# A change to a kernel

A Trainium2 kernel in raw Bass. Each change is traced through the code before it is run; then its result is given, and at the end why.

## The inputs

From the reference program:

~~~python
D_MODEL = 1024
BATCH = 1
SEQ = 256
DEPTH = 1
PLE_DIM = 256
D_POOL = 512
POOL_WINDOWS = (2, 4, 8, 16)
N_POOL_GROUPS = len(POOL_WINDOWS)
POOL_GROUP = D_POOL // N_POOL_GROUPS
D_ATTN = D_MODEL - D_POOL
N_HEADS = 8
HEAD_DIM = D_ATTN // N_HEADS
MOBA_BLOCK = 256
MOBA_TOPK = 3
Q_CHUNK = 32
NUM_BUCKETS = 32
MAX_DISTANCE = 128
D_FF = 2816
CONV_WIDTH = 3
EPS = 1e-6
D_IN = D_POOL + 3 * D_ATTN
DEPTH_2 = 2
CONV_WIDTH_2 = 512
CONV_K = 3
SWA_HEADS = 8
SWA_KV_HEADS = 2
SWA_HEAD_DIM = 64
WINDOW = 128
SWA_BLOCK = 128
GLA_HEADS = 4
GLA_DK = 64
GLA_DV = 128
GLA_GATE_RANK = 16
GLA_GATE_TAU = 16.0
GLA_CHUNK = 64
MLA_HEADS = 4
MLA_Q_RANK = 256
MLA_KV_RANK = 128
MLA_NOPE = 64
MLA_ROPE = 32
MLA_V = 128
MLA_BLOCK = 128
ROPE_THETA = 10000.0
D_FF_2 = ((-(-8 * D_MODEL // 3) + 255) // 256) * 256
ALPHA = (2.0 * DEPTH_2) ** 0.25
BETA = (8.0 * DEPTH_2) ** -0.25
LN_EPS = 1e-5
RMS_EPS = 1e-6
N_EVEN = (DEPTH_2 + 1) // 2
N_ODD = DEPTH_2 // 2
EVEN_IN = sum(EVEN_SPLITS)
def setup_inputs(seed=0):
    out = dict(first_inputs(seed))
    for name, value in second_inputs(seed + 1).items():
        if name != "x":
            out[name + "_2"] = value
    return out
def setup_inputs(seed=0):
    import zlib
    import numpy as np
    out = dict(_drawn_inputs(seed))
    spreads = {}
    factors = {'conv_b': 3.52,
     'ev_sinks_2': 8.0,
     'od_gla_w_gate_2': 3.902,
     'od_gla_b_gate_2': 8.0,
     'od_gla_norm_g_2': 8.0,
     'od_mla_q_norm_g_2': 8.0,
     'od_mla_kv_norm_g_2': 8.0}
    for name, (base, spread) in spreads.items():
        noise = np.random.default_rng([zlib.crc32(name.encode()), seed]).standard_normal(out[name].shape)
        drawn = base * np.exp(spread * noise) if base else spread * noise
        out[name] = __import__('jax').numpy.asarray(drawn.astype(out[name].dtype))
    for name, factor in factors.items():
        out[name] = (out[name] * factor).astype(out[name].dtype)
    return out
~~~

## The kernel

This version passes the check below. Parts that the changes do not touch are left out, as marked.

~~~python
from contextlib import ExitStack
import math
import numpy as np
import concourse.bass as bass
from concourse import mybir
F32 = mybir.dt.float32
F32R = mybir.dt.float32r
U8 = mybir.dt.uint8
ALU = mybir.AluOpType
ACT = mybir.ActivationFunctionType
AX_X = mybir.AxisListType.X
P = 128
SEQ = 256
D = 1024
NCH = D // P
# ... lines 16 to 23 left out
MLA_H, MLA_QK = 4, 96
NEG = -1e30
UNIT = 1024
SLOTS = 6
# ... lines 28 to 47 left out
LEVELS = (0, 1, 2, 4, 8, 16, 32, 64)
class Cursor:
    def __init__(self):
        self.n, self.turn, self.per = 0, None, 0
    def at(self, more=0):
# ... lines 53 to 59 left out
class Chain:
    def __init__(self, eng, sem):
        self.eng, self.sem, self.count = eng, sem, Cursor()
    def done(self, ins):
        self.count.n += 1
        return ins.then_inc(self.sem, 1)
    def settle(self):
        self.eng.wait_ge(self.sem, self.count.at())
def build(nc, d, out):
    with ExitStack() as ctx:
# ... lines 70 to 82 left out
        sq = sb("sq", [P, NCH, SEQ])
        proj = sb("proj", [P, 16, SEQ])
# ... lines 85 to 90 left out
        bias = sb("bias", [P, HEADS, 384])
        logit = sb("logit", [P, 2, 384])
        probT = sb("probT", [P, 2, 384])
        stat = sb("stat", [P, 2, 8])
        work = sb("work", [P, 17, SEQ])
        vec = sb("vec", [P, N_VEC])
        ident = sb("ident", [P, P])
        flip = sb("flip", [P, P])
        mean_w = sb("mean_w", [P, 3, P])
        wpool = sb("wpool", [P, 4, P])
        w_gate = sb("w_gate", [16, 256])
        rel = sb("rel", [BUCKETS + 1, HEADS])
        invc = sb("invc", [P, 4, 16])
        masks = sb("masks", [P, 2, 384])
        rope = sb("rope", [P, SEQ])
        gmask = sb("gmask", [P, len(LEVELS), P], U8)
        scan0 = sb("scan0", [P, SEQ])
        pt = sb("pt", [P, 2, SEQ])
        ps = ctx.enter_context(nc.psum_tensor("ps", [P, 8, 512], F32))
        scratch = nc.dram_tensor("bias_rows", (HEADS, 384), F32, kind="Internal")
        gmask_f = proj[:, 12:16, :].rearrange("p a b -> p (a b)").rearrange("p (l k) -> p l k", l=len(LEVELS))
        skew = y
        strip = work[0:BUCKETS + 1, 15:17, 0:192]
        table = work[0:HEADS, 13:15, 0:192]
        pads = work[:, 0:13, :].rearrange("p a b -> p (a b)")[:, 0:12 * (16 + SEQ)] \
            .rearrange("p (k c t) -> p k c t", k=3, c=4)
        u_pad, pad_b, pad_c = pads[:, 0], pads[:, 1], pads[:, 2]
        h_hi, h_lo = mix_hi[:, 0:2, :], mix_lo[:, 0:2, :]
        p_hi, p_lo = mix_hi[:, 2:4, :], mix_lo[:, 2:4, :]
        h_fp, gate, conv, gate_n = (proj[:, i:i + 2, :] for i in (0, 2, 4, 6))
        flat = work[:, :, :].rearrange("p a b -> p (a b)")
        att = flat[:, 0:1024].rearrange("p (a b) -> p a b", a=2)
# ... lines 123 to 129 stand in the diff
        mk = wide[:, 1024:2048].rearrange("p (h t) -> p h t", h=4)
        mv = wide[:, 2048:3072].rearrange("p (t n) -> p t n", t=2)
        swa_k = y[:, 0, :]
        gla_o = proj[:, 12:16, :].rearrange("p (a c) t -> p a (c t)", a=2)
        names = """vec_loaded consts_loaded late_loaded pool_const table_ready table_copied table_stored skew_loaded
            flip_done bias_copied split_hi_done split_done units_done sq_ready sq_summed mean_done stat_done var_ready tok_rinv_ready spread_done
            x_ready norm_hi operand_ready acc_free z_ready centred evac
            pooled pool_mixed mix_ready scores_done logits_done shift_ready probs_done probs_scaled
            probT_done probT_copied heads_done conv_done gate_act h_ready scaled
            p_hi_done p_split sig_done gate_z gate_zb softplus_done decay_ready decay_exp decayed
            level_done level_kept cross_kept gla_out gla_sq gla_copied
            mla_sq mla_normed rinv_ready mla_hi mla_split rope_done mla_evac
            act_step dve_step result_ready acc_done pool_step gate_summed rinv_copied out_stored""".split()
        S = {n: sem(n) for n in names}
        raw_loaded = [sem(f"raw_loaded_{s}") for s in range(SLOTS)]
        EV_IN, EV_EVEN, EV_ODD = 0, 14, 14 + 19
        x_loaded = [sem(f"x_loaded_{i}") for i in range(4)]
        POOL_CONSTS = 8
        level_bank = (0, 2, 6, 0, 2, 6, 6, 0)
        STATISTICS = (2, 2, 2, 2, 2, 2, 4, 8, 2, 2)
        def bank(b, a=0, n=512):
            return ps[:, b, a:a + n]
        def chunk(b, c):
            return ps[:, b, c * SEQ:c * SEQ + SEQ]
        def acc(c):
            return chunk(c // 2, c % 2)
        def pair(t, i):
            return t[:, 2 * i:2 * i + 2, :]
        def bank2(b):
            return ps[:, b, :].rearrange("p (c t) -> p c t", c=2)
        def vcol(name, c, n=1):
            at = VEC[name] + c
            return vec[:, at:at + n]
        def fp(ap):
            return ap.bitcast(F32)
        def over(ap, n):
            return ap.unsqueeze(1).to_broadcast([ap.shape[0], n, ap.shape[1]])
        def halves(t, m):
            v = t.rearrange("p (g r) -> p g r", r=2 * m)
            return v[:, :, 0:m], v[:, :, m:2 * m]
# ... lines 170 to 174 left out
        def _(sp):
# ... lines 176 to 183 left out
            with sp.Fori(1, rounds) as r:
                at = [sp.snap(r * SLOTS + s) for s in range(SLOTS)]
                for s in range(SLOTS):
                    sp.wait_ge(S["split_done"], r * SLOTS + (s - SLOTS + 1))
                    sp.dma_start(raw[:, s, :], d["stream"][bass.ds(at[s], 1)].rearrange("a p n -> p (a n)")
# ... lines 189 to 196 left out
        consts = [("rel", rel[:]), ("strip", strip), ("ident", ident[:]), ("flip", flip[:]), ("invc", invc[:])]
        late_consts = [("wpool", wpool[:]), ("masks", masks[:]), ("p", pt[:]), ("rope", rope[:]), ("gmask", gmask_f),
                       ("scan0", scan0[:]), ("w_gate", w_gate[:])]
        @block.gpsimd
        def _(pool):
            def inverse_root(i):
                n = STATISTICS[i]
                pool.wait_ge(S["var_ready"], i + 1)
                m = pool.tensor_tensor(tok_rinv[:, 0:n], tok_var[:, 0:n], minus_half[:, 0:n], ALU.pow)
                if i == 2:
                    m.then_inc(S["pool_step"], 1)
                    pool.wait_ge(S["pool_step"], 1)
                    m = pool.tensor_copy(tok_ffn[:], tok_rinv[:, 0:2])
                if i == 3:
                    m.then_inc(S["pool_step"], 1)
                    pool.wait_ge(S["pool_step"], 2)
                    m = pool.tensor_tensor(tok_rinv[:, 0:2], tok_rinv[:, 0:2], tok_ffn[:], ALU.mult)
                m.then_inc(S["tok_rinv_ready"], 1)
            pool.memset(mean_w[:, 0, :], 1.0 / D).then_inc(S["pool_const"], 1)
            pool.memset(mean_w[:, 1, :], 1.0 / 256).then_inc(S["pool_const"], 1)
            pool.memset(mean_w[:, 2, :], 1.0 / 128).then_inc(S["pool_const"], 1)
            pool.memset(minus_half[:], -0.5).then_inc(S["pool_const"], 1)
            pool.memset(pad_b[:, :, 0:16], 0.0).then_inc(S["pool_const"], 1)
            pool.memset(pad_c[:, :, 0:16], 0.0).then_inc(S["pool_const"], 1)
            pool.memset(u_pad[:, :, 0:16], 0.0).then_inc(S["pool_const"], 1)
            inverse_root(0)
            pool.wait_ge(S["table_copied"], 1)
            pool.dma_start(scratch.ap().rearrange("h (a b) -> h a b", a=2), table).then_inc(S["table_stored"], 16)
            pool.wait_ge(S["table_stored"], 16)
            pool.dma_start(skew[:], bass.AP(scratch, 0, [[1, P], [384, HEADS], [1, SEQ]])
                           ).then_inc(S["skew_loaded"], 16)
            pool.wait_ge(S["late_loaded"], 16 * len(late_consts))
# ... lines 229 to 234 stand in the diff
                if i > 2:
                    pool.wait_ge(S["decay_exp"], i - 2)
                m, g = LEVELS[min(i, 7)], gdd[:, i % 2, :]
                bl, br = halves(gb, m)
                dl, dr = halves(g, m)
                ref = bl[:, :, m - 1:m].to_broadcast(list(bl.shape))
                b, dd = quarters(gb), quarters(g)
                if i < 7:
                    pool.tensor_tensor(dl, ref, bl, ALU.subtract).then_inc(S["pool_step"], 1)
                    pool.tensor_tensor(dr, br, ref, ALU.subtract).then_inc(S["decay_ready"], 1)
                elif i == 7:
                    pool.tensor_tensor(dl, ref, bl, ALU.subtract).then_inc(S["pool_step"], 1)
                    pool.tensor_copy(dr, br).then_inc(S["decay_ready"], 1)
# ... lines 248 to 254 stand in the diff
                                       ).then_inc(S["pool_step"], 1)
                    pool.tensor_copy(dd[2], b[2]).then_inc(S["pool_step"], 1)
                    pool.tensor_tensor(dd[3], b[3], b[2][:, :, 63:64].to_broadcast(list(b[0].shape)), ALU.add
                                       ).then_inc(S["decay_ready"], 1)
                if i == inverse_root_at:
                    inverse_root(6)
            for i in range(7, len(STATISTICS)):
                inverse_root(i)
        @block.tensor
        def _(pe):
            unit, sq_count, hidden, head_count = Cursor(), Cursor(), Cursor(), Cursor()
            def take():
                pe.wait_ge(S["split_done"], unit.at(1))
                return unit.n % SLOTS
            def given(last):
                last.then_inc(S["units_done"], 1)
                unit.n += 1
            def three(o, wh, wl, xh, xl, start, stop, **kw):
                pe.matmul(o, wh, xh, start=start, stop=False, **kw)
                pe.matmul(o, wh, xl, start=False, stop=False, **kw)
                return pe.matmul(o, wl, xh, start=False, stop=stop, **kw)
            def first_chunks(o, p, operand):
                slots = (unit.n % SLOTS, (unit.n + 1) % SLOTS)
                for part in (((0,), (1,)) if operand == 0 else ((0, 1),)):
                    pe.wait_ge(S["split_done"], unit.at(part[-1] + 1))
                    for k in range(NCH):
                        if k % 2 == 0:
                            pe.wait_ge(S["norm_hi"], 4 * operand + k // 2 + 1)
                        w = slice(k * P, k * P + P)
                        for i in part:
                            s, dst = slots[i], (o, p)[i]
                            pe.matmul(dst, w_hi[:, s, w], op_hi[:, k, :], start=k == 0, stop=False)
                            pe.matmul(dst, w_lo[:, s, w], op_hi[:, k, :], start=False, stop=False)
                for k in range(NCH):
                    if k % 2 == 0:
                        pe.wait_ge(S["operand_ready"], 4 * operand + k // 2 + 1)
                    w = slice(k * P, k * P + P)
                    m = [pe.matmul(dst, w_hi[:, s, w], op_lo[:, k, :], start=False, stop=k == NCH - 1)
                         for dst, s in zip((o, p), slots)]
                for last in m:
                    given(last)
            def out_chunk(o):
                s = take()
                for k in range(NCH):
                    w = slice(k * P, k * P + P)
                    m = three(o, w_hi[:, s, w], w_lo[:, s, w], op_hi[:, k, :], op_lo[:, k, :], k == 0, k == NCH - 1)
                given(m)
            def in_chunk(xh, xl, first, last, by_bank=True, half=None):
                s = take()
                for c in range(NCH) if half is None else range(4 * half, 4 * half + 4):
                    w = slice(c * P, c * P + P)
# ... lines 306 to 311 left out
            def token_unit(n, xh, xl, k0, kn, last, s=None, col=0, banks=(4, 5)):
                s = take()
                for k in range(kn):
                    w = slice(k * n, k * n + n)
                    for t in range(2):
                        tok = slice(t * P, t * P + P)
                        o = bank(banks[t], 0, n)
# ... lines 319 to 323 left out
            def mean_over_features(b, src):
                for piece in range(1, 4):
                    z_seen[0] += 1
                    pe.wait_ge(S["z_ready"], z_seen[0])
                    for c in (2 * piece, 2 * piece + 1):
                        z = sq[:, c - 2, :] if piece == 1 else src[:, c, :]
# ... lines 330 to 340 left out
            def square_mean(b):
                def src(c):
# ... lines 343 to 345 left out
                    return sq[:, c, :]
                token_means(b, [(0, 0, [lambda c=c: src(c) for c in (0, 1, 4)])])
            sums = [0]
            def spread(places):
                spreads[0] += 1
                pe.wait_ge(S["tok_rinv_ready"], spreads[0])
                for i, (col, b, at) in enumerate(places):
                    m = pe.matmul(bank(b, at, P), tok_rinv[:, col:col + 1].to_broadcast([P, P]), ident[:],
# ... lines 354 to 392 left out
            def attention(n, q, k, v, o, fillers, mixed, between={}):
                h0 = head_count.n
                fillers = [[c if isinstance(c, tuple) else (c, None) for c in f] for f in fillers]
                order = [c for f in fillers for c, _ in f]
# ... lines 397 to 399 left out
                def scores(h):
# ... lines 401 to 403 left out
                    pe.matmul(bank(b, 0, P), q(h)[:, 0:P], k(h)[:, 0:P], start=True, stop=True)
                    pe.matmul(bank(b, P, SEQ), q(h)[:, P:SEQ], k(h), start=True, stop=True
                              ).then_inc(S["scores_done"], 1)
                def turn(h):
# ... lines 408 to 411 left out
                    for j in range(3):
                        m = pe.transpose(bank(6, j * P, P), logit[:, g % 2, j * P:j * P + P], ident[:])
# ... lines 414 to 439 left out
            def bias_tile(h):
# ... lines 441 to 444 left out
                pe.matmul(bank(h % 4, 0, P), flip[:], skew[:, h, P:SEQ], start=True, stop=True)
                pe.matmul(bank(h % 4, P, SEQ), flip[:], skew[:, h, :], start=True, stop=True
# ... lines 447 to 469 left out
            for g in range(4):
                m = pe.matmul(chunk(6 + g // 2, g % 2), wpool[:, g, :], proj[:, g, :], start=True, stop=True)
            m.then_inc(S["pool_mixed"], 1)
            pe.wait_ge(S["evac"], EV_IN + 14)
            attention(
                HEADS,
                q=lambda h: proj[h % 2 * 64:h % 2 * 64 + 64, 4 + h // 2, :],
                k=lambda h: proj[h % 2 * 64:h % 2 * 64 + 64, 8 + h // 2, :],
# ... lines 478 to 487 left out
            for c in range(NCH):
                if c >= 4:
                    pe.wait_ge(S["sig_done"], c - 3)
                if c == 0:
                    first_chunks(chunk(5, 0), chunk(6, 0), 2)
                elif c > 1:
                    out_chunk(chunk(4 + (c + 1) % 4, 0))
            for c in range(17):
                if c >= 4:
                    pe.wait_ge(S["evac"], EV_EVEN + c - 3)
                if c == 0:
                    first_chunks(chunk(0, 0), chunk(1, 0), 3)
                elif c > 1:
                    out_chunk(chunk(c % 4, 0))
            token_unit(128, op_hi, op_lo, 0, 8, True)
            pe.wait_ge(S["evac"], EV_EVEN + 19)
            attention(
                HEADS,
                q=lambda h: proj[h % 2 * 64:h % 2 * 64 + 64, 12 + h // 2, :],
                k=lambda h: swa_k[h % 2 * 64:h % 2 * 64 + 64, :],
                v=lambda h, t: vtok[:, t, h % 2 * 64:h % 2 * 64 + 64],
                o=lambda h: (h % 2 * 64, 12 + h // 2 if h % 2 == 0 else None),
                fillers=[[0], [1], [2], [(3, 0)], [(3, 1)], [(4, 0)], [(4, 1)], [(5, 0)], [(5, 1), (6, 0)], [(6, 1), 7]], mixed=lambda c: c + 9)
            mean_over_features(4, y)
            mean_square(7)
            feed_forward(4)
            mean_over_features(4, y)
            mean_square(7)
            def level(i):
                b = level_bank[i]
                if i:
                    pe.wait_ge(S["decayed"], i)
                before = [j for j in range(i) if level_bank[j] == b]
# ... lines 521 to 535 stand in the diff
                    pe.wait_ge(S["evac"], EV_ODD + c - 3)
                if c == 0:
                    first_chunks(chunk(0, 0), chunk(1, 0), 5)
                elif c > 1:
                    out_chunk(chunk(c % 4, 0))
                if c == 5:
                    pe.wait_ge(S["evac"], EV_ODD + 5)
                    for a in range(2):
                        m = pe.matmul(chunk(7, a), w_gate[:, a * P:a * P + P], proj[0:16, 2, :], start=True, stop=True)
                    m.then_inc(S["gate_z"], 1)
            pe.wait_ge(S["mla_sq"], 1)
            token_means(6, [(0, 1, [sq[:, 4, :], sq[:, 5, :]]), (2, 2, [sq[:, 6, :]])])
            pe.wait_ge(S["evac"], EV_ODD + 12)
            for i in range(4):
                token_unit(512, op_hi, op_lo, 2 * i, 2, i == 3)
                if i == 2:
                    pe.wait_ge(S["rinv_ready"], 1)
                    pe.wait_ge(S["gate_zb"], 1)
                level(i)
                if i == 0:
                    spread([(j, 6, j * P) for j in range(4)])
            level(4)
            level(5)
            s = take()
            pe.wait_ge(S["mla_split"], 1)
            pe.wait_ge(S["level_kept"], 4)
            for h in range(MLA_H):
                for k in range(2):
                    w = slice(k * 512 + h * P, k * 512 + h * P + P)
                    m = three(chunk(h // 2, h % 2), w_hi[:, s, w], w_lo[:, s, w], mix_hi[:, 4 + k, :],
                              mix_lo[:, 4 + k, :], k == 0, k == 1)
            given(m)
            level(6)
            s = take()
            pe.wait_ge(S["level_kept"], 5)
            pe.wait_ge(S["evac"], EV_ODD + 14)
            for h in range(MLA_H):
                w = slice(h * P, h * P + P)
                three(chunk(2 + h // 2, h % 2), w_hi[:, s, w], w_lo[:, s, w], mix_hi[:, 6, :], mix_lo[:, 6, :], True, True)
            for t in range(2):
                a, b = mix_hi[:, 6, t * P:t * P + P], mix_lo[:, 6, t * P:t * P + P]
                pe.matmul(bank(4 + t), a, w_hi[:, s, 512:1024], start=True, stop=False)
                pe.matmul(bank(4 + t), a, w_lo[:, s, 512:1024], start=False, stop=False)
                m = pe.matmul(bank(4 + t), b, w_hi[:, s, 512:1024], start=False, stop=True)
            given(m)
            pe.wait_ge(S["mla_evac"], 1)
            pe.wait_ge(S["rope_done"], 1)
            level(7)
            pe.wait_ge(S["mla_evac"], 3)
            def across():
# ... lines 586 to 595 stand in the diff
                for h in range(GLA_H):
                    a, r = h // 2, h % 2
                    v0, v1 = vtok[:, 0, h * P:h * P + P], vtok[:, 1, h * P:h * P + P]
                    pe.matmul(bank(2 + a, r * SEQ, P), v0, att[:, r, 2 * a * P:2 * a * P + P], start=True, stop=True)
                    pe.matmul(bank(2 + a, r * SEQ + P, P), v1, att[:, r, (2 * a + 1) * P:(2 * a + 2) * P],
                              start=True, stop=False)
                    m = pe.matmul(bank(2 + a, r * SEQ + P, P), v0, cross[:, r, a * P:a * P + P], start=False, stop=True)
                m.then_inc(S["gla_out"], 1)
            def gla_statistic():
                pe.wait_ge(S["gla_sq"], 2)
                token_means(4, [(2 * h, 2, [sq[:, h, :]]) for h in range(GLA_H)])
            attention(
                MLA_H,
                q=lambda h: mq[0:MLA_QK, h, :], k=lambda h: mk[0:MLA_QK, h, :],
                v=lambda h, t: mv[:, t, h * P:h * P + P],
                o=lambda h: (0, 16 + h if h else None),
                fillers=[[], [], [], [4], [5], [6, 7, 0, 1, 2, 3]],
                mixed=lambda c: 17 + c - 4 if c >= 4 else 22 if c < 2 else 24,
                between={0: across, 2: gla_values, 3: lambda: pe.wait_ge(S["gla_copied"], 1), 4: gla_statistic,
                         5: lambda: spread([(2 * h + t, 4 + h // 2, h % 2 * SEQ + t * P)
                                            for h in range(GLA_H) for t in range(2)])})
            mean_over_features(4, y)
            mean_square(7)
            feed_forward(6)
            mean_over_features(4, y)
            mean_square(7)
            assert unit.n == UNITS
        @block.scalar
        def _(act):
            own = Chain(act, S["act_step"])
            unit, split, head_count, hidden = (Cursor() for _ in range(4))
            def split_hi():
                s, turn = split.n % SLOTS, split.n // SLOTS
                act.wait_ge(raw_loaded[s], 16 * turn + 16 if split.turn is None else split.turn * 16 + (16 * turn + 16))
                if split.turn is not None or split.n >= SLOTS:
                    act.wait_ge(S["units_done"], split.at(1 - SLOTS))
# ... lines 632 to 637 left out
            def unit_done():
                act.wait_ge(S["units_done"], unit.at())
# ... lines 640 to 646 left out
            def squares(i, src):
                act.activation(pair(sq, i), src, ACT.Square).then_inc(S["sq_ready"], 1)
# ... lines 649 to 661 left out
            def operand_hi_plus(shift, layer):
                for i in range(4):
                    act.wait_ge(S["scaled"], seen["scaled"] + i + 1)
                    for c in (2 * i, 2 * i + 1):
                        m = act.activation(op_hi[:, c, :], sq[:, c, :], ACT.Identity, bias=vcol(shift, layer * 8 + c))
                    m.then_inc(S["norm_hi"], 1)
                seen["scaled"] += 4
            def copy_out(dst, src, func=ACT.Copy, scale=1.0):
                act.activation(dst, src, func, scale=scale).then_inc(S["evac"], 1)
# ... lines 671 to 679 left out
            def attention(n, fillers, sink=None, between={}):
                h0 = head_count.n
                for t in range(n + 2):
                    if t >= 2:
# ... lines 684 to 687 left out
                        act.activation(probT[:, g % 2, :], bank(6, 0, 384), ACT.Copy).then_inc(S["probT_copied"], 1)
                    for _ in range(fillers[t]):
# ... lines 690 to 745 left out
            for _ in range(3):
# ... lines 747 to 754 left out
            for i in range(4):
                step()
                for h in (2 * i, 2 * i + 1):
                    act.wait_ge(S["flip_done"], h + 1)
                    act.activation(bias[:, h, :], bank(h % 4, 0, 384), ACT.Copy).then_inc(S["bias_copied"], 1)
            unit_done()
            for t in range(2):
                copy_out(vtok[:, t, :], bank(4 + t), scale=tok_rinv[:, t:t + 1])
# ... lines 763 to 776 left out
            for c in range(NCH):
                step()
                unit_done()
                act.activation(sq[:, c, :], chunk(4 + (c + 1) % 4, 0), ACT.Sigmoid).then_inc(S["sig_done"], 1)
            operand_hi(x, "x_ready")
            for c in range(17):
                step()
                unit_done()
                copy_out(proj[:, c, :] if c < 16 else swa_k, chunk(c % 4, 0))
            step()
            unit_done()
            for t in range(2):
                copy_out(vtok[:, t, 0:P], bank(4 + t, 0, P))
# ... lines 790 to 795 left out
            def decay(i):
                act.wait_ge(S["decay_ready"], i)
                if i > 2:
                    act.wait_ge(S["decayed"], i - 2)
                act.activation(gee[:, i % 2, :], gdd[:, i % 2, :], ACT.Exp, scale=1.0 / GLA_TAU
                               ).then_inc(S["decay_exp"], 1)
            places = (8, 9, 10, 11, 2, 0, 1, 3, 4, 5, 6, 7)
            for c in range(12):
                step()
                unit_done()
                copy_out(proj[:, places[c], :], chunk(c % 4, 0), ACT.Silu if c < 4 else ACT.Copy,
                         0.125 if c in (8, 9) else 1.0)
                if c == 6:
                    act.wait_ge(S["gate_zb"], 1)
                    own.done(act.activation(ge, gd, ACT.Abs))
                    own.settle()
                    own.done(act.activation(ge, ge, ACT.Exp, scale=-1.0))
                    own.settle()
                    act.activation(ge, ge, ACT.Ln, bias=1.0).then_inc(S["softplus_done"], 1)
                if c == 8:
                    act.wait_ge(S["evac"], EV_ODD + 8)
                    own.done(act.activation(sq[:, 4:6, :], proj[:, 0:2, :], ACT.Square))
                    act.activation(sq[:, 6, :], proj[:, 3, :], ACT.Square).then_inc(S["mla_sq"], 1)
# ... lines 819 to 827 left out
            for t in range(2):
                copy_out(vtok[:, t, :], bank(4 + t))
# ... lines 830 to 842 left out
            for b in range(2):
                m = act.activation(mv[:, b, :], bank(4 + b), ACT.Copy)
            m.then_inc(S["mla_evac"], 1)
            def gla_leaves():
                act.wait_ge(S["gla_out"], 1)
                for a in range(2):
                    act.activation(pair(sq, a), bank2(2 + a), ACT.Square).then_inc(S["gla_sq"], 1)
                for a in range(2):
                    m = act.activation(gla_o[:, a, :], bank(2 + a), ACT.Copy)
# ... lines 852 to 859 left out
        def _(dve):
            own = Chain(dve, S["dve_step"])
            unit, split, stats, hidden, head_count, ln = (Cursor() for _ in range(6))
            hi_n, means, acc_n, scaled_n = [0], [0], [0], [0]
            def split_lo():
                s = split.n % SLOTS
                dve.wait_ge(S["split_hi_done"], split.at(1))
# ... lines 867 to 873 left out
            def unit_done():
                dve.wait_ge(S["units_done"], unit.at())
            def chained(ins):
                own.done(ins)
                own.settle()
# ... lines 879 to 885 left out
            def sum_squares(half):
# ... lines 887 to 889 left out
                m = dve.tensor_tensor(pair(sq, i), pair(sq, i), pair(sq, i + 1), ALU.add)
                if half:
                    chained(m)
                    m = dve.tensor_tensor(sq[:, 4, :], sq[:, 4, :], sq[:, 5, :], ALU.add)
                m.then_inc(S["sq_summed"], 1)
            sq_seen = [0]
            def hand_statistic(b, eps, deferred=False):
# ... lines 897 to 901 left out
                mean = bank(b, 0, n)
# ... lines 903 to 922 left out
            def post_norm(gain, operand=None, deferred=False):
# ... lines 924 to 929 left out
                own.done(leave(0))
                sum_squares(1)
                for b in (1, 2):
                    own.done(leave(b))
# ... lines 934 to 949 left out
            def layer_norm(gain, shift, layer, final=False):
                for b in range(4):
                    acc_complete(b)
                    m = dve.scalar_tensor_tensor(pair(y, b), pair(x, b), ALPHA, bank2(b), ALU.mult, ALU.add)
                    if b < 2:
                        own.done(m)
                    else:
                        m.then_inc(S["z_ready"], 1)
                    if b == 1:
                        own.settle()
                        dve.tensor_tensor(pair(sq, 0), pair(y, 0), pair(y, 1), ALU.add).then_inc(S["z_ready"], 1)
# ... lines 961 to 972 left out
                for c in range(NCH):
                    own.done(dve.tensor_scalar(y[:, c, :], y[:, c, :], vcol(gain, layer * 8 + c), None, ALU.mult))
                own.settle()
                dve.wait_ge(S["spread_done"], stats.n)
                r = over(chunk(7, 1), 2)
                def piece(i):
                    dve.tensor_tensor(pair(sq, i), pair(y, i), r, ALU.mult).then_inc(S["scaled"], 1)
                    scaled_n[0] += 1
                def rest(c):
                    return dve.scalar_tensor_tensor(op_lo[:, c, :], sq[:, c, :], vcol(shift, layer * 8 + c),
                                                    fp(op_hi[:, c, :]), ALU.add, ALU.subtract)
                def shifted(i):
                    for c in (2 * i, 2 * i + 1):
                        m = dve.tensor_scalar(x[:, c, :], sq[:, c, :], vcol(shift, layer * 8 + c), None, ALU.add)
# ... lines 987 to 992 left out
                else:
                    with_lo(piece, rest)
                    for i in range(4):
                        own.done(shifted(i))
                    own.settle()
# ... lines 998 to 1001 left out
            def logits(g, tile, scale, sink):
# ... lines 1003 to 1006 left out
                dve.scalar_tensor_tensor(logit[:, r, :], bank(4 + r, 0, 384), scale, tile, ALU.mult, ALU.add
                                         ).then_inc(S["logits_done"], 1)
                dve.wait_ge(S["logits_done"], g + 1)
                own.done(dve.reduce_max(stat[:, r, 0:1], logit[:, r, 0:P], AX_X))
# ... lines 1011 to 1016 left out
            def normalise(g, sink):
# ... lines 1018 to 1022 left out
                own.done(dve.tensor_scalar(logit[:, r, 0:P], logit[:, r, 0:P], stat[:, r, 4:5], None, ALU.mult))
                dve.tensor_scalar(logit[:, r, P:384], logit[:, r, P:384], stat[:, r, 5:6], None, ALU.mult
                                  ).then_inc(S["probs_scaled"], 1)
            def attention(n, tile, scale, fillers, per_chunk, sink=None, between={}):
                h0 = head_count.n
                for t in range(n + 2):
# ... lines 1029 to 1037 left out
                    for _ in range(fillers[t]):
# ... lines 1039 to 1047 left out
            def feed_forward(convolve, late=0):
                j0 = hidden.n
                skip = [late]
                def wcol(at, j):
                    return vec[:, bass.ds(j + (VEC["conv_w"] + at), 1)] if not isinstance(j, int) else \
                        vec[:, j + VEC["conv_w"] + at:j + VEC["conv_w"] + at + 1]
# ... lines 1054 to 1082 left out
                with dve.Fori(0, turns) as i:
                    unit.enter(i, 6)
                    split.enter(i, 6)
                    own.count.enter(i, per)
# ... lines 1087 to 1092 left out
                    own.count.leave(turns)
# ... lines 1094 to 1105 left out
            for _ in range(3):
                split_lo()
            for c in range(16):
# ... lines 1109 to 1118 left out
                if c < 12:
                    unit_done()
                    dve.tensor_tensor(u_pad[:, c, 16:] if c < 4 else proj[:, c, :], chunk(c % 4, 0), rinv[:, 0:SEQ],
# ... lines 1122 to 1130 left out
                if c == 7:
                    sums = [pad_b, pad_c, pad_b, pad_c]
                    for g in range(4):
                        own.done(dve.scalar_tensor_tensor(proj[:, g, :], sums[g][:, g, 16:], 0.5 ** (g + 1),
                                                          u_pad[:, g, 16:], ALU.mult, ALU.subtract))
                    own.settle()
                    for g in range(4):
                        own.done(dve.tensor_tensor(proj[:, g, 0:16], sums[g][:, g, 16:32], invc[:, g, :], ALU.mult))
                    own.settle()
                    dve.tensor_tensor(proj[:, 0:4, 0:16], proj[:, 0:4, 0:16], u_pad[:, :, 16:32], ALU.subtract
# ... lines 1141 to 1154 left out
            for c in range(NCH):
                step()
                dve.wait_ge(S["sig_done"], c + 1)
                chained(dve.tensor_tensor(sq[:, c, :], sq[:, c, :], acc(c), ALU.mult))
                m = dve.tensor_tensor(x[:, c, :], x[:, c, :], sq[:, c, :], ALU.add)
                if c % 2:
                    m.then_inc(S["x_ready"], 1)
            for i in range(4):
                lo_piece(i, x)
            for c in range(18):
                step()
                if c == 13:
                    dve.wait_ge(S["evac"], EV_EVEN + 12)
                    z = proj[:, 4:8, :]
                    chained(dve.tensor_tensor(z, z, proj[:, 8:12, :], ALU.mult))
                if c == 14:
                    for tap in (2, 1, 0):
                        for g in range(4):
                            w = vcol("ev_conv_w", 4 * tap + g)
                            if tap == 2:
                                m = dve.tensor_scalar(sq[:, g, :], z[:, g, :], w, None, ALU.mult)
                            else:
                                a = 2 - tap
                                m = dve.scalar_tensor_tensor(sq[:, g, a:], z[:, g, 0:SEQ - a], w, sq[:, g, a:],
                                                             ALU.mult, ALU.add)
                            own.done(m)
                        own.settle()
                if c == 15:
                    chained(dve.tensor_tensor(sq[:, 0:4, :], sq[:, 0:4, :], proj[:, 0:4, :], ALU.mult))
                if c == 16:
                    put_mix(0, 4, sq[:, 0:4, :])
            attention(HEADS, lambda h: masks[:, 1, :], DH ** -0.5, [1, 1, 1, 0, 1, 0, 1, 0, 1, 2], 2,
                      sink=lambda h: h // 2 + 4 * (h % 2))
            layer_norm("ln_mix_g", "ln_mix_b", 0)
            feed_forward(False)
# ... lines 1190 to 1211 stand in the diff
            lo_q, hi_q = slice(64, 96), slice(96, 128)
# ... lines 1213 to 1218 stand in the diff
                    dve.wait_ge(S["gate_z"], 1)
                    own.done(dve.tensor_scalar(gd[:, 0:SEQ], chunk(7, 0), vcol("b_gate", 0), None, ALU.add))
                    dve.tensor_scalar(gd[:, SEQ:512], chunk(7, 1), vcol("b_gate", 1), None, ALU.add
                                      ).then_inc(S["gate_zb"], 1)
                if c == 7:
                    own.done(dve.tensor_tensor(turned_k[:, 0, :], proj[lo_q, 2, :], cos, ALU.mult))
                    chained(dve.tensor_tensor(turned_k[:, 1, :], proj[hi_q, 2, :], sin, ALU.mult))
# ... lines 1226 to 1231 stand in the diff
                    dve.tensor_tensor_scan(gb[:, SEQ:512], scan0[:], gd[:, SEQ:512], 0.0, ALU.mult, ALU.add
                                           ).then_inc(S["gate_summed"], 1)
            hand_statistic(6, RMS_EPS)
            dve.wait_ge(S["evac"], EV_ODD + 12)
            for i in range(1, 7):
                if i < 5:
                    step()
                decayed(i, LEVELS[i])
                if i > 1:
                    keep(i - 2)
                if i == 2:
                    dve.wait_ge(S["spread_done"], stats.n)
                    dve.tensor_copy(rinv[:], bank(6)).then_inc(S["rinv_ready"], 1)
                    dve.wait_ge(S["rinv_ready"], 1)
                    for j in range(2):
                        own.done(dve.scalar_tensor_tensor(y[:, j, :], proj[:, j, :], vcol("q_g", j), rinv[:, 0:SEQ],
                                                          ALU.mult, ALU.mult))
                    dve.scalar_tensor_tensor(y[:, 2, :], proj[:, 3, :], vcol("kv_g", 0), rinv[:, SEQ:512],
                                             ALU.mult, ALU.mult).then_inc(S["mla_normed"], 1)
                if i == 4:
                    dve.wait_ge(S["mla_hi"], 1)
                    dve.tensor_tensor(mix_lo[:, 4:7, :], y[:, 0:3, :], fp(mix_hi[:, 4:7, :]), ALU.subtract
                                      ).then_inc(S["mla_split"], 1)
            step()
            decayed(7, LEVELS[7])
            keep(5)
            turned = sq[lo_q, 4:8, :]
            unit_done()
            for b in range(2):
                own.done(dve.tensor_tensor(mq[lo_q, 2 * b:2 * b + 2, :],
                                           ps[lo_q, b, :].rearrange("p (c t) -> p c t", c=2), over(cos, 2), ALU.mult))
                own.done(dve.tensor_tensor(turned[:, 2 * b:2 * b + 2, :],
                                           ps[hi_q, b, :].rearrange("p (c t) -> p c t", c=2), over(sin, 2), ALU.mult))
            own.settle()
            dve.tensor_tensor(mq[lo_q, :, :], mq[lo_q, :, :], turned, ALU.add).then_inc(S["rope_done"], 1)
            step()
            keep(6)
            decayed(8, 128)
# ... lines 1270 to 1277 stand in the diff
                for a in range(2):
                    o, gr = gla_o[:, a, :], proj[:, 8 + 2 * a:10 + 2 * a, :].rearrange("p c t -> p (c t)")
                    chained(dve.scalar_tensor_tensor(o, o, vcol("gla_g", 0), bank(4 + a), ALU.mult, ALU.mult))
                    chained(dve.tensor_tensor(o, o, gr, ALU.mult))
                    put_mix(2 * a, 2, o.rearrange("p (c t) -> p c t", c=2))
            attention(MLA_H, lambda h: masks[:, 0, :], MLA_QK ** -0.5, [0, 0, 0, 1, 1, 6], 1,
                      between={0: keep_across, 4: lambda: hand_statistic(4, RMS_EPS), 5: gla_norm_and_gate})
            layer_norm("ln_mix_g", "ln_mix_b", 1)
            feed_forward(False, late=2)
            layer_norm("ln_ffn_g", "ln_ffn_b", 1, final=True)
            assert unit.n == UNITS and split.n == UNITS, (unit.n, split.n)
def units_of(w, per_chunk):
    k, n = w.shape
    t = w.reshape(k // P, P, n // P, P)
    if per_chunk == "out":
        return t.transpose(2, 1, 0, 3).reshape(n // P, P, k)
    return t.transpose(0, 1, 2, 3).reshape(k // P, P, n)
def token_units(w):
    k, n = w.shape
    per = UNIT // n
    return w.reshape(k // P // per, per, P, n).transpose(0, 2, 1, 3).reshape(-1, P, UNIT)
def feed_forward_units(w_gate, w_up, w_down):
    g, u, dn = units_of(w_gate, "out"), units_of(w_up, "out"), units_of(w_down, "in")
    order = [g[0], u[0], g[1], u[1]]
    for j in range(2, NFF):
        order += [dn[j - 2], g[j], u[j]]
    return np.stack(order + [dn[NFF - 2], dn[NFF - 1]])
def stream_of(i):
    zero = lambda k, n: np.zeros((k, n), np.float32)
    w = i["w_in"][0]
    parts = [units_of(w[:, 0:1536], "out"), token_units(w[:, 1536:]), units_of(i["w_out"][0], "in"),
             feed_forward_units(i["w_up"][0][:, :D_FF], i["w_up"][0][:, D_FF:], i["w_down"][0]),
             units_of(i["w_ple"][0], "in"), units_of(i["w_ple_gate"][0], "out")]
# ... lines 1311 to 1317 left out
    gq, gk, gv, low, gr, cq, ckv, kr = np.split(w, np.cumsum([256, 256, 512, 16, 512, 256, 128])[:7], axis=1)
    turned = lambda t: np.concatenate([t[:, 16:], t[:, :16]], 1)
    misc = np.concatenate([low, zero(D, 48), kr, turned(kr)], 1)
    parts += [units_of(np.concatenate([gr, misc, cq, ckv, gq, gk], 1), "out"), token_units(gv)]
# ... lines 1322 to 1324 left out
    kk = [np.concatenate([ukv[:, h * 192:h * 192 + 64], zero(P, 64)], 1) for h in range(MLA_H)]
    vv = [ukv[:, h * 192 + 64:h * 192 + 192] for h in range(MLA_H)]
    parts += [np.concatenate([q[:P], q[P:]], 1)[None], np.concatenate(kk + vv, 1)[None],
# ... lines 1328 to 1341 left out
def constants():
# ... lines 1343 to 1357 left out
    gmask = [(s == t)] + [(s // (2 * m) == t // (2 * m)) & (s % (2 * m) < m) & (t % (2 * m) >= m) for m in LEVELS[1:]]
# ... lines 1359 to 1364 left out
    return {"strip": strip.reshape(BUCKETS + 1, 2, 192), "flip": np.eye(P)[::-1], "ident": np.eye(P),
            "invc": np.tile(invc[None], (P, 1, 1)), "masks": np.stack([causal, window], 1), "rope": rope,
            "gmask": np.stack(gmask, 1),
# ... lines 1368 to 1392 left out
~~~

## The check

Each version is built for the chip and then run in the instruction-level simulator with its race detector on. The run must end, and the outputs must be finite and agree with the reference within bounds. A version can fail by a data race, a semaphore race, a deadlock, NaN or inf, wrong values, a read of memory that it has not written, or a refusal by the build. The simulator fills memory that was never written with NaN and refuses most reads of bytes that still belong to an earlier tile. The race detector takes semaphore waits and drains, with what follows from them, as order. Queue order serves between TensorE's matmuls and transposes, except in the row-tile case below; on another engine it does not order a compute instruction's write after an earlier compute instruction's read, whatever the distance. It also counts as data races, when nothing orders them, two engines on one PSUM bank and 32-partition quadrant, reads included; two matmuls from different row tiles of one tiling mode into one bank and quadrant; and two Pool instructions in which different Q7 cores both read or both write the same 16 partitions, the cores being counted from each operand's start partition. A wait on an engine's compute instruction covers its earlier compute instructions. Most reads of SBUF or PSUM bytes last written under another tensor's name are refused, padding included.

## Change 1, to the kernel above

~~~diff
--- before.py
+++ after.py
@@ -123,7 +123,8 @@
         gb, gd, ge = flat[:, 1024:1536], flat[:, 1536:2048], flat[:, 2048:2560]
         gdd = proj[:, 12:16, :].rearrange("p (a c) t -> p a (c t)", a=2)
         gee = flat[:, 1536:2560].rearrange("p (a b) -> p a b", a=2)
-        gqk = flat[:, 2560:3584].rearrange("p (a b) -> p a b", a=2)
+        gk = flat[:, 2560:3584].rearrange("p (i b) -> p i b", i=2)
+        gq = [v.rearrange("p b (h k) -> p b h k", h=2) for v in (sq[:, 0:4, :], y[:, 4:8, :])]
         cross = flat[:, 3584:4096].rearrange("p (a b) -> p a b", a=2)
         wide = bias[:, :, :].rearrange("p a b -> p (a b)")
         mq = wide[:, 0:1024].rearrange("p (h t) -> p h t", h=4)
@@ -229,6 +230,7 @@
             pool.tensor_copy(gmask[:], gmask_f).then_inc(S["pool_const"], 1)
             for i in range(1, 6):
                 inverse_root(i)
+            pool.memset(gk, 0.0).then_inc(S["pool_step"], 1)
             pool.wait_ge(S["gate_summed"], 1)
             inverse_root_at = 2
             for i in range(1, 9):
@@ -248,7 +250,7 @@
                 else:
                     pool.tensor_tensor(dd[0], b[0][:, :, 63:64].to_broadcast(list(b[0].shape)), b[0], ALU.subtract
                                        ).then_inc(S["pool_step"], 1)
-                    pool.wait_ge(S["pool_step"], 2 + 8)
+                    pool.wait_ge(S["pool_step"], 3 + 8)
                     pool.tensor_tensor(dd[0], dd[0], b[1][:, :, 63:64].to_broadcast(list(b[0].shape)), ALU.add
                                        ).then_inc(S["pool_step"], 1)
                     pool.tensor_tensor(dd[1], b[1][:, :, 63:64].to_broadcast(list(b[0].shape)), b[1], ALU.subtract
@@ -521,15 +523,16 @@
                 if before:
                     pe.wait_ge(S["level_kept"], before[-1] + 1)
                 for a in range(2):
-                    for h in range(2):
-                        r = slice(h * 64, h * 64 + 64)
-                        for t in range(2):
-                            if i:
-                                at = a * SEQ + t * P
-                                kk = qq = gqk[r, i % 2, at:at + P]
-                            else:
-                                kk, qq = proj[r, 6 + a, t * P:t * P + P], proj[r, 4 + a, t * P:t * P + P]
-                            mm = pe.matmul(bank(b + h, (2 * a + t) * P, P), kk, qq, start=True, stop=True)
+                    for t in range(2):
+                        at = a * SEQ + t * P
+                        if i:
+                            mm = pe.matmul(bank(b + a, t * SEQ, SEQ), gk[:, i % 2, at:at + P],
+                                           gq[i % 2][:, 2 * a + t, :, :], start=True, stop=True)
+                            continue
+                        for h in range(2):
+                            r = slice(h * 64, h * 64 + 64)
+                            mm = pe.matmul(bank(b + h, (2 * a + t) * P, P), proj[r, 6 + a, t * P:t * P + P],
+                                           proj[r, 4 + a, t * P:t * P + P], start=True, stop=True)
                 mm.then_inc(S["level_done"], 1)
             for c in range(12):
                 if c >= 4:
@@ -586,10 +589,8 @@
                 pe.wait_ge(S["decayed"], 8)
                 pe.wait_ge(S["level_kept"], 7)
                 for a in range(2):
-                    for h in range(2):
-                        r = slice(h * 64, h * 64 + 64)
-                        m = pe.matmul(bank(6 + h, a * P, P), gqk[r, 0, a * SEQ:a * SEQ + P],
-                                      gqk[r, 0, a * SEQ + P:a * SEQ + SEQ], start=True, stop=True)
+                    m = pe.matmul(bank(6, a * SEQ, SEQ), gk[:, 0, a * SEQ:a * SEQ + P], gq[0][:, 2 * a + 1, :, :],
+                                  start=True, stop=True)
                 m.then_inc(S["level_done"], 1)
             def gla_values():
                 pe.wait_ge(S["cross_kept"], 1)
@@ -1190,22 +1191,38 @@
             layer_norm("ln_ffn_g", "ln_ffn_b", 0)
             def decayed(i, m):
                 dve.wait_ge(S["decay_exp"], i)
+                if i == 1:
+                    own.settle()
+                    dve.wait_ge(S["pool_step"], 3)
                 if i > 2:
                     dve.wait_ge(S["level_done"], i - 1)
-                dst = gqk[:, i % 2 if m <= 64 else 0, :]
-                (ol, orr), (el, er) = halves(dst, m), halves(gee[:, i % 2, :], m)
+                e = gee[:, i % 2, :]
+                (ol, _), (el, _) = halves(gk[:, i % 2, :], m), halves(e, m)
                 kl, _ = halves(proj[:, 6:8, :].rearrange("p a t -> p (a t)"), m)
-                _, qr = halves(proj[:, 4:6, :].rearrange("p a t -> p (a t)"), m)
                 own.done(dve.tensor_tensor(ol, el, kl, ALU.mult))
-                dve.tensor_tensor(orr, er, qr, ALU.mult).then_inc(S["decayed"], 1)
+                queries = proj[:, 4:6, :].rearrange("p a t -> p (a t)")
+                for h in range(2):
+                    r = slice(h * 64, h * 64 + 64)
+                    if m <= 64:
+                        dst = gq[i % 2][r, :, h, :].rearrange("p b (g k) -> p b g k", k=2 * m)[:, :, :, m:2 * m]
+                        er, qr = (v[r, :].rearrange("p (b g k) -> p b g k", b=4, k=2 * m)[:, :, :, m:2 * m]
+                                  for v in (e, queries))
+                    else:
+                        dst = gq[i % 2][r, :, h, :].rearrange("p (a t) k -> p a t k", t=2)[:, :, 1, :]
+                        er, qr = (v[r, :].rearrange("p (a t k) -> p a t k", a=2, t=2)[:, :, 1, :] for v in (e, queries))
+                    m_ = dve.tensor_tensor(dst, er, qr, ALU.mult)
+                    if h == 0:
+                        own.done(m_)
+                m_.then_inc(S["decayed"], 1)
             def keep(i):
                 dve.wait_ge(S["level_done"], i + 1)
                 if i:
                     dve.wait_ge(S["level_kept"], i)
-                mask = gmask[:, i, :].unsqueeze(1).to_broadcast([P, 4, P])
+                mask = gmask[:, i, :].unsqueeze(1).unsqueeze(1).to_broadcast([P, 2, 2, P])
+                into = att[:, :, :].rearrange("p h (a t k) -> p " + ("a t h k" if i else "h a t k"), a=2, t=2)
                 for r in range(2):
-                    m = dve.copy_predicated(att[:, r, :].rearrange("p (a k) -> p a k", a=4), mask,
-                                            bank(level_bank[i] + r).rearrange("p (a k) -> p a k", a=4))
+                    m = dve.copy_predicated(into[:, r], mask,
+                                            bank(level_bank[i] + r).rearrange("p (a b k) -> p a b k", a=2, b=2))
                     if r == 0:
                         own.done(m)
                 m.then_inc(S["level_kept"], 1)
@@ -1213,6 +1230,7 @@
             cos, sin = rope[lo_q, :], rope[hi_q, :]
             turned_k = y[lo_q, 4:7, :]
             own.done(dve.memset(att, 0.0))
+            own.done(dve.memset(gq[0], 0.0))
             for c in range(12):
                 step()
                 if c == 6:
@@ -1226,6 +1244,8 @@
                     chained(dve.tensor_tensor(turned_k[:, 2, :], turned_k[:, 0, :], turned_k[:, 1, :], ALU.add))
                     own.done(dve.tensor_copy(mk[lo_q, :, :], over(turned_k[:, 2, :], 4)))
                 if c == 8:
+                    own.settle()
+                    own.done(dve.memset(gq[1], 0.0))
                     dve.wait_ge(S["softplus_done"], 1)
                     chained(dve.scalar_tensor_tensor(gd, gd, 0.0, ge, ALU.min, ALU.subtract))
                     own.done(dve.tensor_tensor_scan(gb[:, 0:SEQ], scan0[:], gd[:, 0:SEQ], 0.0, ALU.mult, ALU.add))
@@ -1270,8 +1290,8 @@
             keep(7)
             def keep_across():
                 dve.wait_ge(S["level_done"], 9)
-                own.done(dve.tensor_copy(cross[:, 0, :], bank(6, 0, SEQ)))
-                dve.tensor_copy(cross[:, 1, :], bank(7, 0, SEQ)).then_inc(S["cross_kept"], 1)
+                dve.tensor_copy(cross[:, :, :].rearrange("p h (a k) -> p a h k", a=2),
+                                bank(6).rearrange("p (a h k) -> p a h k", a=2, h=2)).then_inc(S["cross_kept"], 1)
             def gla_norm_and_gate():
                 dve.wait_ge(S["spread_done"], stats.n)
                 dve.wait_ge(S["gla_copied"], 1)
~~~

### Trace

1. Hunks in order.
- Views: `gqk` becomes `gk` (`flat[2560:3584]`, [P,2,512]); new `gq[0]` = `sq[:, 0:4]`, `gq[1]` = `y[:, 4:8]`, each [P,4,2,128].
- Pool: `memset(gk, 0.0)` increments `pool_step`; the later wait goes from 2+8 to 3+8.
- PE `level(i)`: for i>0, four K=128, N=256 matmuls into `bank(b+a, t*SEQ, SEQ)`; level 0 keeps its row-tiled matmuls with t outside h.
- PE `across`: two K=128 matmuls into bank 6.
- DVE `decayed`: new waits at i==1; keys to `gk`, queries to `gq` per head.
- DVE `keep`: 4-D views of `att`, mask and bank.
- DVE memsets of `gq[0]` (before the c loop) and `gq[1]` (c==8).
- `keep_across`: one copy out of bank 6.

2. Is the `pool_step` count right? `inverse_root(2)` and `inverse_root(3)` give 2, the memset gives 3. Loop trips i=1..7 give one each: 10. The first subtract of i=8 gives 11 = 3+8, so the wait matches. DVE's `wait_ge(S["pool_step"], 3)` is met only by the memset, since increments come from one engine and trip 1 follows it.

3. Does the Pool memset of `gk` overwrite bytes still being read? `flat[2560:3584]` is `work` rows 10 to 13, earlier part of `pads` (to element 3264) and `table` (row 13). The memset follows `inverse_root(5)`, which waits `var_ready` ≥ 6 from DVE, long after the pooling reads; a wait on an engine's compute instruction covers its earlier compute instructions. Pool's own `table` DMA is closed by `wait_ge(S["table_stored"], 16)`. `decayed(1)` writes `gk` only after `pool_step` ≥ 3, and PE reads after `decayed`. Both sides are ordered.

4. Is the arithmetic kept? Level i: out[key, (h,q)] = sum over 128 partitions of `gk`·`gq[:, b, h, :]`. For column block h, `dst` writes only partitions `r` = 64h..64h+63; the other half stays 0 from the memsets, so only head h contributes. Unwritten halves of `gk` and `gq` hold zero or an older level's finite values; `gmask` keeps only left-half keys against right-half queries. At m=128 (i=8), `ol` covers `gk[:, 0]` 0:128 and 256:384, and `dst` covers blocks 1 and 3 whole, exactly what `across` reads. The values agree provided the zero halves stay zero and finite.

5. Do `keep` and `keep_across` place the blocks correctly? For i>0 bank b+a is laid out (t,h,k), and `into[:, r]` with "a t h k" is [P,t,h,k] at a=r. For i=0 bank b+h is (a,t,k), matching "h a t k". Bank 6 in `across` is (a,h,k), and the `cross` view "p a h k" matches; `gla_values` reads `cross[:, r, a*P:...]` as before. Each operand has at most three free dims; one PSUM input per instruction.

6. PSUM conflicts? Level 0: h=0 goes to bank b, h=1 to bank b+1, so row tiles never share a bank. New matmuls use all 128 rows with start=True, stop=True; a second start clears bits, not data, and nothing accumulates. `across` writes bank 6 after `level_kept` ≥ 7, covering level 6's reads of banks 6 and 7. The attention lines around bank 6 are left out; the `between` slot is unchanged and now uses one bank fewer.

7. Does anything else write `sq[:, 0:4]` while `gq[0]` is live? ACT's Square at c==8 writes `sq[:, 4:7]`, and `turned` is `sq[lo_q, 4:8]`: disjoint. `gla_leaves` writes `pair(sq, a)` after `gla_out`, which PE raises after `across`, so PE's reads are covered, and DVE's writes through `decayed` ≥ 8.

8. Does anything else write `y[:, 4:8]`? `turned_k` = `y[lo_q, 4:7]` is written at c==7 and read by the copy into `mk`, counted by `own.done`. At c==8 `own.settle()` precedes `memset(gq[1])`, ordering the write after that read. `y[:, 0:3]` of the MLA norm is disjoint. Earlier `y` reads by `piece` are covered by the `own.settle()` ending `layer_norm`. `decayed(1)` starts with `own.settle()`, so both memsets precede the query writes.

9. Is `memset(gq[0])` ordered after the last readers of `sq[:, 0:4]`? It follows `layer_norm("ln_ffn_g", "ln_ffn_b", 0)` with no wait of its own. Readers in that norm: DVE's `rest(c)` and `shifted(i)`, and ACT's `operand_hi_plus`, which reads `sq[:, c]` and increments `norm_hi`. The non-final branch is `with_lo(piece, rest)`, then `own.done(shifted(i))` for i=0..3, then `own.settle()`. That settle waits on the last `shifted`, covering every earlier DVE read. For ACT: `rest(c)` reads `fp(op_hi[:, c, :])`, written by the same activation that reads `sq[:, c]`, so `rest` cannot be race-free without a wait on `norm_hi` for all four pieces; the body of `with_lo` is left out. Given that data dependence, the ACT reads precede the memset. PE's reads of `sq` in `mean_over_features` and `mean_square` are covered by `wait_ge(S["spread_done"], stats.n)`.

10. Rewrites of `gq` and `gk` against PE reads? `decayed(i)`, i>2, waits `level_done` ≥ i−1, meaning levels 0..i−2 are done, and i−2 is the previous reader of slot i%2. Trip 3: waits 2, level 1 done, slot 1 free. Trip 8: waits 7, level 6 done, slot 0 free. Trip 2 has no earlier reader. The earlier DVE writes to the same slot are ordered through PE: `decayed` → level → `level_done`. `decayed` increments on the h=1 instruction, covering the key and h=0 writes.

11. Did a name change break a constant? `own.done(m_)` adds `dve_step` counts tracked by the Cursor. In `decayed` the size `m` is not reassigned, since the new result is `m_`. At m=1 (i=1), `dst` is [64,4,64,1] with steps 256, 2, 1; `er` and `qr` are [64,4,64,1]. At m=64 the shape is [64,4,1,64]. Shapes agree. Both SBUF inputs start at the same partition (0 or 64), as the Trainium skill page "VectorE: DVE Perf Modes" requires for two SBUF inputs.

12. PE operands: `gq[..][:, 2a+t, :, :]` is [128,2,128], contiguous 256 fp32 columns, against an output of 256 columns inside one bank; stationary is 128×128 fp32. All bytes are read under their own tensor names `sq`, `y`, `work`, and all are written by a memset first, so no NaN enters the products. Stale decayed values are finite: each was computed and used at an earlier level.

13. Deadlock? DVE at `decayed(1)` waits `decay_exp` ≥ 1, which already follows Pool's trip 1 and so the memset; the new wait adds no cycle.

14. Weighing: no step shows a fault. The riskiest new access is `memset(gq[0])` over `sq[:, 0:4]`, closed for DVE by the `own.settle()` ending `layer_norm` and for ACT by the `op_hi` dependence of `rest`; next is `memset(gq[1])`, closed by the `own.settle()` at c==8. A residual risk lies in a refusal of the strided 4-D `copy_predicated` views. The forecast is a pass.

Verdict before the run: it passes the check (chance of passing: 77 in 100).

### Result

The version passed the check.

## Why change 1 passed

A near version failed with a data race:

~~~text
RaceCondition: Single-core race (core 0)
WRITE(y) without proper synchronization with prior op READ(y) which is DVE instruction #793, but this WRITE is only synchronized with DVE instructions through #792.
Prior Instruction I-6443 : DVE TensorCopy wait:S[dve_step]>=330 out=[dt.float32@bias_set+197632:[[3072, 32], [1, 1024]]] in=[dt.float32@y_set+132608:[[2048, 32], [0, 4], [1, 256]]]  update:S[dve_step]++1
Current Instruction I-6446 : DVE Memset out=[dt.float32@y_set+1024:[[2048, 128], [1, 1024]]] mode=Const constant=0  update:S[dve_step]++1
~~~

From that version to this one:

~~~diff
--- before.py
+++ after.py
@@ -532,5 +532,5 @@
                         for h in range(2):
                             r = slice(h * 64, h * 64 + 64)
-                            mm = pe.matmul(bank(b + a, t * SEQ + h * P, P), proj[r, 6 + a, t * P:t * P + P],
+                            mm = pe.matmul(bank(b + h, (2 * a + t) * P, P), proj[r, 6 + a, t * P:t * P + P],
                                            proj[r, 4 + a, t * P:t * P + P], start=True, stop=True)
                 mm.then_inc(S["level_done"], 1)
@@ -1220,8 +1220,8 @@
                     dve.wait_ge(S["level_kept"], i)
                 mask = gmask[:, i, :].unsqueeze(1).unsqueeze(1).to_broadcast([P, 2, 2, P])
-                into = att[:, :, :].rearrange("p h (a t k) -> p a t h k", a=2, t=2)
+                into = att[:, :, :].rearrange("p h (a t k) -> p " + ("a t h k" if i else "h a t k"), a=2, t=2)
                 for r in range(2):
                     m = dve.copy_predicated(into[:, r], mask,
-                                            bank(level_bank[i] + r).rearrange("p (t h k) -> p t h k", t=2, h=2))
+                                            bank(level_bank[i] + r).rearrange("p (a b k) -> p a b k", a=2, b=2))
                     if r == 0:
                         own.done(m)
@@ -1245,4 +1245,5 @@
                     own.done(dve.tensor_copy(mk[lo_q, :, :], over(turned_k[:, 2, :], 4)))
                 if c == 8:
+                    own.settle()
                     own.done(dve.memset(gq[1], 0.0))
                     dve.wait_ge(S["softplus_done"], 1)
~~~

The weakest place is the new `memset(gq[1], 0.0)`. `gq[1]` is `y[:, 4:8, :]`, and `turned_k = y[lo_q, 4:7, :]` lies inside it. At c==7, `tensor_copy(mk[lo_q, :, :], over(turned_k[:, 2, :], 4))` reads `y[64:96, 6]` and is only counted by `own.done`, with no wait after it. The memset is the next write to those bytes on the same engine. The deciding rule comes from the check's statement and the message: off TensorE, queue order does not order a write after an earlier read; a semaphore wait does. The `own.settle()` at the head of `if c == 8:` waits on `dve_step` up to that copy.

The near version lacked this line. It also sent level 0's two row tiles into one bank, which the check's statement counts as a data race but this message does not report; the other two hunks undo that, as step 6 found for this version. Its message names I-6443, a TensorCopy reading `y_set+132608` with pattern `[[2048, 32], [0, 4], [1, 256]]`: 64·2048 + 6·256 = 132608, so partition 64, row 6, broadcast four times. The write is I-6446, a Memset at `y_set+1024` over 1024 elements, rows 4 to 7. It was synchronized through #792, while the copy is #793, one short.

In the kernel before the change the same unsettled copy was harmless, because no memset of those rows followed it. The Trainium skill measures same-engine read-after-write hazards on VectorE; whether this write-after-read would corrupt data on a chip is not run.

The trace in hindsight. The forecast was right. Step 8 decided it: it found `turned_k` inside `gq[1]` and closed the hazard with the `own.settle()` at c==8, the line the near version lacked. Step 14 ranked it second, behind `memset(gq[0])`. Step 9 rested on the left-out body of `with_lo`, step 6 on left-out attention lines around bank 6, and step 3 on the left-out DVE lines that raise `var_ready`. The pass settles those three orderings for the race detector, and it settles the doubt about a build refusal of the 4-D `copy_predicated` views.

To carry over. When a new view aliases rows of an existing tensor and is cleared by a VectorE memset, list the last readers of those rows, same-engine ones included, and check that a semaphore wait (or, for the same-engine ones, an explicit drain) covering them stands before the memset.
